# A change to a kernel

A Trainium2 kernel in raw Bass. Each change is traced through the code before it is run; then its result is given, and at the end why.

## The inputs

From the reference program:

~~~python
D_MODEL = 1024
BATCH = 1
SEQ = 512
DEPTH = 2
DEC_BATCH = 1
DEC_SEQ = 64
PAST_LEN = 1024
CHUNK = 64
N_PREV_CHUNKS = 8
N_BAND = N_PREV_CHUNKS + 1
BAND_ROWS = N_PREV_CHUNKS * CHUNK
D_MIX = D_MODEL
HEADS_A = 8
HEAD_DIM_A = 64
WIDTH_A = HEADS_A * HEAD_DIM_A
HEADS_R = 4
HEAD_DIM_R = 128
WIDTH_R = HEADS_R * HEAD_DIM_R
N_PROJ = 3 * WIDTH_A + 4 * WIDTH_R
REL_CLIP = 2 * CHUNK
D_FF = -(-8 * D_MODEL // (3 * 256)) * 256
ROPE_BASE = 10000.0
RMS_EPS = 1e-6
GN_EPS = 1e-5
NEG_INF = -1e30
kernel_name = "hybrid_band_attn_retention_stream_step"
_drawn_inputs = setup_inputs
def setup_inputs(seed: int = 0) -> dict:
    key = jax.random.key(seed)
    ks = jax.random.split(key, 16)
    a_rows = min(BAND_ROWS, PAST_LEN)
    nrm = lambda k, shape, s: jax.random.normal(k, shape, jnp.float32) * s
    return {
        "x_prompt": nrm(ks[0], (BATCH, SEQ, D_MODEL), 1.0),
        "x_sample": nrm(ks[1], (DEC_BATCH, DEC_SEQ, D_MODEL), 1.0),
        "cache_a_k": nrm(ks[2], (DEPTH, DEC_BATCH, a_rows, HEADS_A, HEAD_DIM_A), 1.0),
        "cache_a_v": nrm(ks[3], (DEPTH, DEC_BATCH, a_rows, HEADS_A, HEAD_DIM_A), 1.0),
        "state_ret": nrm(ks[4], (DEPTH, DEC_BATCH, HEADS_R, HEAD_DIM_R, HEAD_DIM_R), 0.5),
        "norm_mix": 1.0 + nrm(ks[5], (DEPTH, D_MODEL), 0.02),
        "w_in": nrm(ks[6], (DEPTH, D_MODEL, N_PROJ), D_MODEL ** -0.5),
        "q_norm": 1.0 + nrm(ks[7], (DEPTH, HEAD_DIM_A), 0.02),
        "k_norm": 1.0 + nrm(ks[8], (DEPTH, HEAD_DIM_A), 0.02),
        "rel_table": nrm(ks[9], (DEPTH, HEADS_A, 2 * REL_CLIP + 1), 0.1),
        "ret_norm": 1.0 + nrm(ks[10], (DEPTH, WIDTH_R), 0.02),
        "w_out": nrm(ks[11], (DEPTH, D_MIX, D_MODEL), D_MIX ** -0.5),
        "norm_ffn": 1.0 + nrm(ks[12], (DEPTH, D_MODEL), 0.02),
        "w_gate": nrm(ks[13], (DEPTH, D_MODEL, D_FF), D_MODEL ** -0.5),
        "w_up": nrm(ks[14], (DEPTH, D_MODEL, D_FF), D_MODEL ** -0.5),
        "w_down": nrm(ks[15], (DEPTH, D_FF, D_MODEL), D_FF ** -0.5),
    }
def setup_inputs(seed=0):
    import zlib
    import numpy as np
    out = dict(_drawn_inputs(seed))
    spreads = {}
    factors = {'q_norm': 8.0,
     'k_norm': 2.693,
     'rel_table': 4.834,
     'ret_norm': 4.476,
     'norm_ffn': 2.759,
     'cache_a_k': 8.0,
     'cache_a_v': 8.0}
    for name, (base, spread) in spreads.items():
        noise = np.random.default_rng([zlib.crc32(name.encode()), seed]).standard_normal(out[name].shape)
        drawn = base * np.exp(spread * noise) if base else spread * noise
        out[name] = __import__('jax').numpy.asarray(drawn.astype(out[name].dtype))
    for name, factor in factors.items():
        out[name] = (out[name] * factor).astype(out[name].dtype)
    return out
~~~

## The kernel

This version passes the check below. Parts that the changes do not touch are left out, as marked.

~~~python
import concourse.bass as bass
from concourse import mybir
from contextlib import ExitStack
F32 = mybir.dt.float32
F32R = mybir.dt.float32r
ALU = mybir.AluOpType
ACT = mybir.ActivationFunctionType
P = 128
DEPTH = 2
D = 1024
KD = D // P
SEQ, DEC, PAST = 512, 64, 1024
TOK = SEQ + DEC
HALF = TOK // 2
QT = SEQ // P
TT = QT + 1
HA, DA = 8, 64
HR, DR = 4, 128
WA, WR = HA * DA, HR * DR
# ... lines 20 to 24 left out
U_IN = (3 * WA + 4 * WR) // P
U_OUT = D // P
U_GROUP = 2 * FT + U_OUT
U_LAYER = U_IN + U_OUT + GROUPS * U_GROUP
RING = 2
STRIP = 5 * P
# ... lines 31 to 35 left out
C_ID = 0
# ... lines 37 to 47 left out
def tok(t):
    return slice(t * P, t * P + rows(t))
def rows(t):
    return P if t < QT else DEC
def backwards(ap, n):
    dims = [list(d) for d in ap.ap]
    step, count = dims[-1]
    assert count == n
    dims[-1] = [-step, n]
    return bass.AP(tensor=ap.tensor, offset=ap.offset + step * (n - 1), ap=dims)
def build(nc, x_prompt, x_sample, cache_k, cache_v, state_in, norm_mix, w_in, q_norm, k_norm, rel_table,
# ... lines 59 to 61 left out
    with ctx:
        ROW = TOK * 4
        base = (nc.sbuf_base + 31) // 32 * 32
        A_X = base
        A_MIX = A_X + KD * ROW
        A_SH = A_MIX + 2 * KD * ROW
# ... lines 68 to 74 left out
        mix = place("mix", [P, KD, 2, TOK], F32R, A_MIX)
        qk = place("qk", [P, 2 * WA // P, TOK], F32, A_SH)
        kc_tok = place("kc_tok", [P, QT, P], F32, A_SH)
        kc_t = place("kc_t", [P, SEQ], F32, A_SH + SEQ * 4)
        vc_tok = place("vc_tok", [P, RING, QT, P], F32, A_SH + 2 * SEQ * 4)
        q_rev = place("q_rev", [P, WA // P, TOK], F32, A_SH + 8 * ROW)
# ... lines 81 to 127 left out
        ps = ctx.enter_context(nc.psum_tensor("ps", [P, 8, 512], F32))
        def sem(name):
            return ctx.enter_context(nc.semaphore(name))
        raw_loaded = [sem(f"raw_loaded{s}") for s in range(RING)]
        hi_done, lo_done, w_used, evacuated = sem("hi_done"), sem("lo_done"), sem("w_used"), sem("evacuated")
# ... lines 133 to 139 stand in the diff
        rms_stat, rms_root, rms_inv, rms_bcast, rms_row = (sem(n) for n in (
            "rms_stat", "rms_root", "rms_inv", "rms_bcast", "rms_row"))
        rope_rows = sem("rope_rows")
        qk_stat, qk_root, qk_inv, qk_bcast, qk_normed = (sem(n) for n in (
            "qk_stat", "qk_root", "qk_inv", "qk_bcast", "qk_normed"))
        ret_ready, tok_ps, tok_evac, g_silu = (sem(n) for n in ("ret_ready", "tok_ps", "tok_evac", "g_silu"))
        ka_out, va_out = sem("ka_out"), sem("va_out")
        strip_loaded = [sem(f"strip_loaded{s}") for s in range(RING)]
        strip_masked = sem("strip_masked")
        kc_loaded = sem("kc_loaded")
        vc_loaded = [sem(f"vc_loaded{s}") for s in range(RING)]
        kct_ps, kct_evac = sem("kct_ps"), sem("kct_evac")
        s_ps, biased, exped, pt_ps, pt_evac, pv_done = (sem(n) for n in (
            "s_ps", "biased", "exped", "pt_ps", "pt_evac", "pv_done"))
        sums_inv, o_normed, ot_ps, ot_out, ot_hi, ot_lo = (sem(n) for n in (
            "sums_inv", "o_normed", "ot_ps", "ot_out", "ot_hi", "ot_lo"))
        dmask_loaded = [sem(f"dmask_loaded{s}") for s in range(RING)]
        state_loaded = sem("state_loaded")
        kd_ps, kd_evac, r_ps, decayed, sv_done, qd_ready = (sem(n) for n in (
            "kd_ps", "kd_evac", "r_ps", "decayed", "sv_done", "qd_ready"))
        bn_parts, bn_done, gn_root, gn_inv, gn_normed, or_ps, or_done, or_hi, or_lo = (sem(n) for n in (
            "bn_parts", "bn_done", "gn_root", "gn_inv", "gn_normed", "or_ps", "or_done", "or_hi", "or_lo"))
        st_ps, st_sum, st_swapped, st_done = (sem(n) for n in ("st_ps", "st_sum", "st_swapped", "st_done"))
        st_stored = [sem(f"st_stored{s}") for s in range(RING)]
        gate_silu, act_f, act_hi, act_lo = (sem(n) for n in ("gate_silu", "act_f", "act_hi", "act_lo"))
        passed = {e.engine: sem(f"passed_{i}") for i, e in enumerate((nc.gpsimd, nc.scalar, nc.vector, nc.tensor))}
        y_ps, y_copied, y_out = sem("y_ps"), sem("y_copied"), sem("y_out")
        block = ctx.enter_context(nc.Block())
        ident = cst[:, C_ID:C_ID + P]
# ... lines 169 to 177 left out
        def wait_apart(eng, *waits):
            for semaphore, count in waits:
                eng.wait_ge(semaphore, count)
            eng.sem_inc(passed[eng.engine], 1)
        FIRST_OUT = U_IN
        FIRST_FFN = U_IN + U_OUT
        DOWN = 2 * FT
        ITEMS_A = [(h, t) for h in range(HA) for t in range(TT)]
        ITEMS_R = [(h, t) for h in range(HR) for t in range(TT)]
        NA, NR = len(ITEMS_A), len(ITEMS_R)
        STEPS_A = NA + 4
        FIRST_HALF = 3 * WA // P
# ... lines 190 to 197 stand in the diff
        def half_bank(i):
            return i % 2 if i < FIRST_R else 6 + i % 2
        @block.sync
        def _(sp):
# ... lines 202 to 206 left out
            def load(slot, n, src, k):
                sp.wait_ge(hi_done, n + 1)
                sp.wait_ge(lo_done, n + 1)
                sp.dma_start(w_raw[:, slot, 0:k, :], src).then_inc(raw_loaded[slot], 16)
            with sp.Fori(0, DEPTH) as l:
# ... lines 212 to 221 left out
                sp.wait_ge(tok_evac, 3 * TT * l + TT)
# ... lines 223 to 247 left out
        def _(pool):
# ... lines 249 to 252 left out
            with pool.Fori(0, DEPTH) as l:
                def load_strip(h):
# ... lines 255 to 257 left out
                    src = bass.AP(tensor=window.tensor, offset=window.offset, ap=[[1, P], [1, STRIP]])
# ... lines 259 to 298 left out
                for h in range(HR):
# ... lines 300 to 302 left out
                    for i, dst in enumerate((ns_prompt, ns_sample)):
                        pool.dma_start(dst[l, 0, h], st_out[:, h % RING, i, :]).then_inc(st_stored[h % RING], 16)
        @block.scalar
        def _(eng):
            def hi(slot, count, n, k):
                eng.wait_ge(raw_loaded[slot], count)
                eng.wait_ge(w_used, n + 1)
                nc.scalar.activation(w_hi[:, slot, 0:k, :], w_raw[:, slot, 0:k, :], ACT.Copy).then_inc(hi_done, 1)
            def norm_in(l, which, dst, k):
                eng.wait_ge(evacuated, x_count(l, which) + k + 1)
                nc.scalar.activation(dst[:, k, 0, :], x[:, k, :], ACT.Copy,
                                     scale=gain[:, which * KD + k:which * KD + k + 1]).then_inc(h_hi, 1)
            def square_in(l, which, sq, k):
                eng.wait_ge(evacuated, x_count(l, which) + k + 1)
# ... lines 317 to 323 left out
            def tok_copy(l, group, dst, t):
                eng.wait_ge(tok_ps, 3 * TT * l + TT * group + t + 1)
                nc.scalar.activation(dst[0:rows(t), t, :], ps[0:rows(t), 4 + t % 4, :], ACT.Copy).then_inc(tok_evac, 1)
            for l in range(DEPTH):
# ... lines 328 to 330 left out
                for i, src in enumerate((q_norm, k_norm)):
                    for half in range(2):
# ... lines 333 to 341 stand in the diff
                unit_hi(0)
                eng.wait_ge(gain_cur, l + 1)
                for k in range(KD):
                    norm_in(l, 0, mix, k)
# ... lines 346 to 353 stand in the diff
                    eng.wait_ge(evacuated, U_LAYER * l + n + EV + 1)
                    nc.scalar.activation(mix_sq[:, n, :], qk[:, n, :], ACT.Square).then_inc(sq_done, 1)
                for n in range(9, 12):
                    unit_hi(n)
# ... lines 358 to 361 left out
                nc.scalar.activation(qk_root_col[:, SEQ:TOK], ps[0:16, 7, 0:DEC], ACT.Sqrt, scale=1.0 / DA,
                                     bias=cst[0:16, C_EPS:C_EPS + 1]).then_inc(qk_root, 1)
                unit_hi(12)
                def half_unit(i):
                    if i % 2 == 0:
                        unit_hi(FIRST_HALF + i // 2 + 1)
                for i in range(PRE):
                    half_unit(i)
                    if i == 0:
                        for t in range(TT):
                            tok_copy(l, 0, va, t)
                for t in range(TT):
# ... lines 374 to 390 stand in the diff
                        continue
                    h, t = ITEMS_A[k]
                    r, w = rows(t), P * (t + 1) if t < QT else TOK
                    if k >= 2 * TT:
                        eng.wait_ge(sums_inv, HA * l + h - 1)
                    eng.wait_ge(biased, NA * l + k + 1)
# ... lines 397 to 402 left out
                def attn_hi(p):
                    eng.wait_ge(w_used, U_LAYER * l + U_IN + RING)
                    eng.wait_ge(ot_out, HA // 2 * l + p + 1)
                    nc.scalar.activation(mix[:, p, 0, :], q_rev[:, p, :], ACT.Copy).then_inc(ot_hi, 1)
                def ret_keys(h):
# ... lines 408 to 410 left out
                    for t in range(TT):
                        bank, c = (0, P * t) if t < QT else (1, 0)
                        last = nc.scalar.activation(kd_tok[0:rows(t), h % 2, t, :], ps[0:rows(t), bank, c:c + P], ACT.Copy,
# ... lines 414 to 420 left out
                def gate_silu_of(h):
                    eng.wait_ge(evacuated, U_LAYER * l + U_IN - HR + h + EV + 1)
                    nc.scalar.activation(gate[:, h, :], gate[:, h, :], ACT.Silu).then_inc(g_silu, 1)
# ... lines 424 to 449 stand in the diff
                    def group_hi(i, s, k=KD):
                        hi(s, 8 * U_LAYER * l + 8 * i + (8 * (FIRST_FFN + U_GROUP * g - s) + 16),
                           U_LAYER * l + i + (FIRST_FFN + U_GROUP * g), k)
                    def silu(f):
                        eng.wait_ge(evacuated, U_LAYER * l + 2 * f + (FIRST_FFN + U_GROUP * g + EV + 1))
                        nc.scalar.activation(work[:, 0, :], work[:, 0, :], ACT.Silu).then_inc(gate_silu, 1)
                    def act_high(f):
                        wait_apart(eng, (act_f, GROUPS * FT * l + f + (FT * g + 1)))
                        nc.scalar.activation(act[:, bass.ds(f, 1), 0, :].rearrange("p a b -> p (a b)"), work[:, 2, :],
                                             ACT.Copy).then_inc(act_hi, 1)
# ... lines 460 to 489 left out
        def _(dve):
# ... lines 491 to 499 left out
            def norm_lo(l, which, dst, k):
                dve.wait_ge(h_hi, 2 * KD * l + which * KD + k + 1)
                nc.vector.scalar_tensor_tensor(dst[:, k, 1, :], x[:, k, :], gain[:, which * KD + k:which * KD + k + 1],
                                               dst[:, k, 0, :].bitcast(F32), ALU.mult, ALU.subtract).then_inc(h_lo, 1)
# ... lines 504 to 512 left out
            def rms_rows(l, which):
                dve.wait_ge(rms_bcast, 2 * l + which + 1)
                nc.vector.tensor_copy(row_f[:, 0:SEQ], ps[:, 7, :])
                nc.vector.tensor_copy(row_f[:, SEQ:TOK], ps[:, 6, P:P + DEC]).then_inc(rms_row, 1)
                dve.wait_ge(rms_row, 2 * l + which + 1)
            dve.sem_inc(lo_done, RING)
            dve.sem_inc(evacuated, RING)
# ... lines 520 to 528 left out
            for k in range(KD):
                b = 4 + 2 * (k % 2)
                if k == KD // 2:
                    dve.wait_ge(gains_ps, 1)
                    nc.vector.tensor_copy(gains[:, 0:DEPTH, :], cols).then_inc(gains_set, 1)
                    dve.wait_ge(gains_set, 1)
                    nc.vector.tensor_scalar(gains[:, 0:DEPTH, 2 * KD], cols[:, :, 2 * KD], -(DA ** -0.5), None,
                                            ALU.mult).then_inc(gains_set, 1)
# ... lines 537 to 544 stand in the diff
                dve.wait_ge(gain_cur, l + 1)
                unit_lo(0)
                for k in range(KD):
                    norm_lo(l, 0, mix, k)
# ... lines 549 to 556 stand in the diff
                unit_lo(3)
                projected(U_LAYER * l + 2)
                nc.vector.tensor_tensor(halves(qk[:, 2, :]), ps[:, 4:6, 0:HALF], halves(row_f[:]), ALU.mult).then_inc(evacuated, 1)
                dve.wait_ge(const_in, 32)
                for dst, table in ((rcos, cos), (rsin, sin)):
                    nc.vector.tensor_tensor(dst[:, 0:SEQ], row_f[:, 0:SEQ], table, ALU.mult)
                    last = nc.vector.tensor_tensor(dst[:, SEQ:TOK], row_f[:, SEQ:TOK], table[:, 0:DEC], ALU.mult)
# ... lines 564 to 572 left out
                def half_unit(i):
                    n, half = FIRST_HALF + i // 2, i % 2
                    c = slice(HALF * half, HALF * half + HALF)
                    bank = ps[:, half_bank(i), 0:HALF]
                    if half == 0:
                        unit_lo(n + 1)
                        dve.wait_ge(half_ps, UNITS_H * l + n - FIRST_HALF + 1)
                    else:
                        projected(U_LAYER * l + n)
                    out = evacuated if half else half_out
                    if n < FIRST_HALF + 8:
                        if i >= 2:
                            dve.wait_ge(ret_ready, 16 * l + i - 1)
                        dst, H = qk_ret[:, n - FIRST_HALF, c], P // 2
                        nc.vector.tensor_tensor(dst, bank, rcos[:, c], ALU.mult)
                        nc.vector.tensor_tensor(vt[0:H, 0, c], bank[H:P, :], rsin[H:P, c], ALU.mult)
                        nc.vector.tensor_tensor(vt[H:P, 0, c], bank[0:H, :], rsin[0:H, c], ALU.mult).then_inc(out, 1)
                        dve.wait_ge(*(out, U_LAYER * l + n + EV + 1) if half else (out, UNITS_H * l + n - FIRST_HALF + 1))
                        nc.vector.tensor_tensor(dst, dst, vt[:, 0, c], ALU.add).then_inc(ret_ready, 1)
                    else:
                        j = n - FIRST_HALF - 8
                        if i == 16 + half:
                            dve.wait_ge(ret_ready, 16 * l + 16)
                        dst = vt[:, j, c] if j < 4 else gate[:, j - 4, c]
                        nc.vector.tensor_tensor(dst, bank, row_f[:, c], ALU.mult).then_inc(out, 1)
                def qk_normalise(i):
# ... lines 599 to 601 left out
                    src = (qk[:, j, 0:SEQ], qk[:, j, SEQ:TOK])
                    if j < 4:
# ... lines 604 to 606 left out
                        dst = backwards(q_rev[:, j, SEQ:TOK], DEC)
                    else:
                        nc.vector.scalar_tensor_tensor(src[0], src[0], g, ps[:, b, :], ALU.mult, ALU.mult)
                        dst = src[1]
# ... lines 611 to 619 left out
                def add_bias(k):
                    h, t = ITEMS_A[k]
                    r, w = rows(t), P * (t + 1) if t < QT else TOK
                    waits = [(s_ps, NA * l + k + 1)]
                    if t == 0:
                        waits.append((strip_masked, HA * l + h + 1))
                    if k >= 3:
                        waits.append((pt_ps, NA * l + k - 2))
                    wait_apart(dve, *waits)
                    if t < QT:
                        src, bias = ps[:, 2 + t % 2, 0:w], strip[:, h % RING, STRIP - w:STRIP]
                        dst = work[:, k % 3, 0:w]
                    else:
                        src, bias = ps[0:r, 2:4, 0:HALF], halves(strip[P - DEC:P, h % RING, 0:TOK])
                        dst = halves(work[0:r, k % 3, :])
                    nc.vector.tensor_tensor_reduce(out=dst, in0=src, in1=bias, scale=1.0, scalar=3e38, op0=ALU.add,
                                                   op1=ALU.min, accum_out=least[0:r, k % 4:k % 4 + 1]).then_inc(biased, 1)
                def probs_out(k):
                    h, t = ITEMS_A[k]
                    dve.wait_ge(pt_ps, NA * l + k + 1)
                    if k >= 2:
                        dve.wait_ge(pv_done, NA * l + k - 1)
# ... lines 642 to 647 left out
                def head_normalise(h):
                    dve.wait_ge(exped, NA * l + TT * (h + 1))
                    nc.vector.reciprocal(rsum[:, h % 2, 0:QT], sums[:, h % 2, 0:QT])
                    nc.vector.reciprocal(rsum[0:DEC, h % 2, QT:TT], sums[0:DEC, h % 2, QT:TT]).then_inc(sums_inv, 1)
                    dve.wait_ge(sums_inv, HA * l + h + 1)
                    dve.wait_ge(pv_done, NA * l + TT * (h + 1))
                    p, c = h // 2, DA * (h % 2)
                    if p >= RING:
                        dve.wait_ge(ot_ps, HA // 2 * l + p - 1)
                    nc.vector.tensor_tensor(o_tok[:, p % 2, 0:QT, c:c + DA],
                                            ps[:, 6 + h % 2, 0:QT * DA].rearrange("p (t d) -> p t d", t=QT),
                                            rsum[:, h % 2, 0:QT].unsqueeze(2).to_broadcast([P, QT, DA]), ALU.mult)
                    nc.vector.tensor_scalar(o_tok[0:DEC, p % 2, QT, c:c + DA], ps[0:DEC, 6 + h % 2, QT * DA:TT * DA],
                                            rsum[0:DEC, h % 2, QT:TT], None, ALU.mult).then_inc(o_normed, 1)
                def attn_lo(p):
# ... lines 663 to 672 stand in the diff
                        probs_out(k - 2)
                def mask_scores(k):
# ... lines 675 to 677 left out
                    dve.wait_ge(r_ps, NR * l + k + 1)
                    if t == 0:
                        dve.wait_ge(dmask_loaded[h % RING], 16 * HR // RING * l + 16 * (h // RING + 1))
                    if k >= 3:
                        dve.wait_ge(sv_done, NR * l + k - 2)
                    nc.vector.tensor_tensor(work[0:r, k % 3, 0:w], ps[0:r, 2 + k % 2, 0:w], dmask[0:r, h % RING, c:c + w],
                                            ALU.mult).then_inc(decayed, 1)
                def query_decay(h):
                    dve.wait_ge(ret_ready, 16 * l + 16)
                    if h >= RING:
                        dve.wait_ge(sv_done, NR * l + TT * (h - RING + 1))
# ... lines 689 to 692 left out
                def group_stats(h):
                    dve.wait_ge(sv_done, NR * l + TT * (h + 1))
# ... lines 695 to 712 left out
                def gated(h):
                    dve.wait_ge(or_ps, HR * l + h + 1)
                    dve.wait_ge(st_ps, HR * l + min(h + 2, HR))
                    dve.wait_ge(g_silu, HR * l + h + 1)
                    g = gain[:, 2 * KD + 2 + h:2 * KD + 3 + h]
                    nc.vector.scalar_tensor_tensor(gate[:, h, 0:SEQ], ps[:, 0, :], g, gate[:, h, 0:SEQ], ALU.mult, ALU.mult)
                    nc.vector.scalar_tensor_tensor(gate[:, h, SEQ:TOK], ps[:, 1, 0:DEC], g, gate[:, h, SEQ:TOK],
                                                   ALU.mult, ALU.mult).then_inc(or_done, 1)
                def gated_lo(h):
                    dve.wait_ge(or_hi, HR * l + h + 1)
                    nc.vector.tensor_tensor(mix[:, 4 + h, 1, :], gate[:, h, :], mix[:, 4 + h, 0, :].bitcast(F32), ALU.subtract).then_inc(or_lo, 1)
                def states(h):
                    H = P // 2
# ... lines 726 to 740 left out
                        last = nc.vector.scalar_tensor_tensor(st_out[:, h % RING, i, :], st_tmp[:, i, :], cst[:, c:c + 1],
                                                              st_swap[:, i, :], ALU.mult, ALU.add)
# ... lines 743 to 774 stand in the diff
                    if c > 1:
                        add_square(l, 1, ffn_sq, c - 1)
# ... lines 777 to 780 left out
                for g in range(GROUPS):
# ... lines 782 to 786 left out
                    def product(f):
                        dve.wait_ge(gate_silu, GROUPS * FT * l + f + (FT * g + 1))
                        dve.wait_ge(evacuated, U_LAYER * l + 2 * f + (first + 1 + EV + 1))
# ... lines 790 to 828 left out
                        group_lo(U_GROUP, 0)
                    add_to_x(U_LAYER * l + first + DOWN + U_OUT - 1, 1, U_OUT - 1)
# ... lines 831 to 836 stand in the diff
                    pe.wait_ge(evacuated, n + EV - 1)
                    bank = 2 * slot
                for k in range(nk):
                    if ready:
# ... lines 841 to 851 stand in the diff
                pe.wait_ge(sq_sum, (KD - 1) * (2 * l + which + 1))
                for t in range(TT):
                    last = nc.tensor.matmul(ps[0:rows(t), 6, t:t + 1], sq[:, 0, tok(t)], cst[:, C_ONE:C_ONE + 1],
                                            start=True, stop=True)
                last.then_inc(rms_stat, 1)
            def rms_spread(l, which):
                pe.wait_ge(rms_inv, 2 * l + which + 1)
                for t in range(TT):
                    r = rows(t)
                    dst = ps[:, 7, tok(t)] if t < QT else ps[:, 6, P:P + DEC]
                    last = nc.tensor.transpose(dst, inv[0:r, t:t + 1].to_broadcast([r, P]), ident[0:r, 0:r])
                last.then_inc(rms_bcast, 1)
            def to_tokens(l, group, tiles):
                for t in range(TT):
                    if t == 4:
                        wait_apart(pe, (tok_evac, 3 * TT * l + TT * group + 1))
# ... lines 868 to 870 left out
            pe.sem_inc(w_used, RING)
            pe.wait_ge(ident_in, 16)
            for k in range(KD):
                b = 4 + 2 * (k % 2)
                if k == KD // 2:
                    pe.wait_ge(gains_in, 16 * 7 * DEPTH)
                    n = DEPTH * GAINS
                    nc.tensor.transpose(ps[:, 0, 0:n], gain_rows, ident[0:n, 0:n]).then_inc(gains_ps, 1)
                if k % (KD // 2) == 0:
# ... lines 880 to 885 stand in the diff
                    last = nc.tensor.transpose(dst, stage[0:r, t, P * k:P * k + P], ident[0:r, 0:r])
# ... lines 887 to 892 stand in the diff
                def mix_ready(k):
                    pe.wait_ge(h_lo, 2 * KD * l + k + 1)
# ... lines 895 to 912 left out
                def half_unit(i):
                    n, half = FIRST_HALF + i // 2, i % 2
                    if half == 0:
                        pe.wait_ge(lo_done, U_LAYER * l + n + RING + 1)
                    if i < 2:
                        pe.wait_ge(evacuated, U_LAYER * l + n - 2 + EV + 1)
                    elif half == 0:
                        pe.wait_ge(half_out, UNITS_H * l + n - FIRST_HALF)
                    else:
                        pe.wait_ge(evacuated, U_LAYER * l + n - 1 + EV + 1)
                    for k in range(KD):
                        for j, (w, part) in enumerate(PASSES):
                            last = nc.tensor.matmul(ps[:, half_bank(i), 0:HALF], w[:, n % 2, k, :],
                                                    mix[:, k, part, HALF * half:HALF * half + HALF],
                                                    start=k == 0 and j == 0, stop=k == KD - 1 and j == 2)
                    last.then_inc(w_used if half else half_ps, 1)
# ... lines 929 to 935 left out
                for i in range(PRE):
                    half_unit(i)
                    if i == 0:
                        pe.wait_ge(evacuated, U_LAYER * l + 11 + EV + 1)
                        pe.wait_ge(qk_root, l + 1)
                        to_tokens(l, 0, vt)
                    elif i <= 4:
                        if i == 1:
                            pe.wait_ge(qk_inv, l + 1)
                            pe.wait_ge(tok_evac, 3 * TT * l + TT)
                        spread_roots(2 * i - 2)
                        spread_roots(2 * i - 1)
                pe.wait_ge(qk_normed, 8 * l + 8)
                to_tokens(l, 1, qk[:, 4:8, :])
# ... lines 950 to 958 stand in the diff
                    hr = head_rows(h)
                    q, keys = q_rev[hr, h // 2, tok(t)], qk[hr, 4 + h // 2, :]
                    waits = []
                    if t in (0, QT) and k:
# ... lines 963 to 972 stand in the diff
                        nc.tensor.matmul(ps[:, 2 + t % 2, 0:P * (t + 1)], q, keys[:, 0:P * (t + 1)],
                                         start=True, stop=True).then_inc(s_ps, 1)
                    else:
                        wait_apart(pe, *waits)
                        cached = kc_t[hr, :]
                        nc.tensor.matmul(ps[0:DEC, 2, 0:HALF], q, cached[:, 0:HALF], start=True, stop=True)
                        nc.tensor.matmul(ps[0:DEC, 3, 0:SEQ - HALF], q, cached[:, HALF:SEQ], start=True, stop=True)
                        nc.tensor.matmul(ps[0:DEC, 3, SEQ - HALF:HALF], q, keys[:, SEQ:TOK],
                                         start=True, stop=True).then_inc(s_ps, 1)
                def probs(k):
                    h, t = ITEMS_A[k]
                    waits = [(exped, NA * l + k + 1)]
                    if k >= 2:
                        waits.append((pt_evac, NA * l + k - 1))
                    wait_apart(pe, *waits)
                    b, src = 4 + k % 2, work[:, k % 3, :]
                    if t < QT:
                        for s in range(t + 1):
                            last = nc.tensor.transpose(ps[:, b, P * s:P * s + P], src[:, P * s:P * s + P], ident)
                    else:
                        idr = ident[0:DEC, 0:DEC]
                        for s in range(QT):
                            nc.tensor.transpose(ps[:, b, DEC * s:DEC * s + DEC], src[0:DEC, P * s:P * s + P], idr)
                        last = nc.tensor.transpose(ps[0:DEC, b, QT * DEC:TT * DEC], src[0:DEC, SEQ:TOK], idr)
                    last.then_inc(pt_ps, 1)
                def values(k):
                    h, t = ITEMS_A[k]
                    b, c, src = 6 + h % 2, DA * h, pt[:, k % 2, :]
# ... lines 1001 to 1006 stand in the diff
                                                    start=s == 0, stop=s == t)
                    else:
                        p = h // 2
                        pe.wait_ge(vc_loaded[p % RING], 16 * (HA // 2 // RING) * l + 16 * (p // RING + 1))
                        vc = vc_tok[:, p % RING, :, :]
                        out = ps[0:DEC, b, QT * DA:TT * DA]
                        for s in range(QT):
                            nc.tensor.matmul(out, src[:, DEC * s:DEC * s + DEC], vc[:, s, DA * (h % 2):DA * (h % 2) + DA],
                                             start=s == 0, stop=False)
                        last = nc.tensor.matmul(out, src[0:DEC, QT * DEC:TT * DEC], va[0:DEC, QT, c:c + DA],
                                                start=False, stop=True)
# ... lines 1018 to 1027 stand in the diff
                for k in range(STEPS_A):
                    if k in AT_A:
                        half_unit(PRE + AT_A.index(k))
                    if k % (2 * TT) == 0 and k < NA:
                        cache_keys(k // (2 * TT))
                    if k < NA:
                        scores(k)
                    if 0 <= k - 2 < NA:
                        probs(k - 2)
                    if 0 <= k - 3 < NA:
                        values(k - 3)
# ... lines 1039 to 1045 stand in the diff
                        pe.wait_ge(or_done, HR * l + h - 1)
                    if h:
                        pe.wait_ge(st_sum, HR * l + h)
                    for t in range(TT):
                        dst = ps[:, 0, tok(t)] if t < QT else ps[0:DEC, 1, 0:P]
                        last = nc.tensor.transpose(dst, qk_ret[:, 4 + h, tok(t)], ident)
                    last.then_inc(kd_ps, 1)
                def ret_scores(k):
                    h, t = ITEMS_R[k]
                    if k >= 2:
                        wait_apart(pe, (decayed, NR * l + k - 1))
# ... lines 1057 to 1064 left out
                def ret_values(k):
                    h, t = ITEMS_R[k]
                    pe.wait_ge(decayed, NR * l + k + 1)
# ... lines 1068 to 1074 left out
                    else:
# ... lines 1076 to 1078 left out
                        else:
                            pe.wait_ge(or_done, HR * l + h)
# ... lines 1081 to 1095 left out
                def ret_out(h):
                    pe.wait_ge(gn_normed, HR * l + h + 1)
                    pe.wait_ge(st_sum, HR * l + h + 1)
                    for t in range(TT):
                        r = rows(t)
                        dst = ps[:, 0, tok(t)] if t < QT else ps[:, 1, 0:DEC]
                        last = nc.tensor.transpose(dst, o_tok[0:r, h % 2, t, :], ident[0:r, 0:r])
                    last.then_inc(or_ps, 1)
                pe.wait_ge(ot_out, HA // 2 * l + HA // 2)
# ... lines 1105 to 1111 stand in the diff
                    if i == 0 and h < HR:
                        ret_keys(h)
                    if k < NR:
                        ret_scores(k)
                    if 0 <= k - 2 < NR:
                        ret_values(k - 2)
                    if i == 4 and h >= 1:
                        ret_out(h - 1)
                    if i == 4 and h < HR:
                        ret_states(h)
                def mixed(k):
                    if k < 4:
                        pe.wait_ge(ot_lo, HA // 2 * l + k + 1)
# ... lines 1125 to 1133 stand in the diff
                        unit(U_LAYER * l + c + (FIRST_OUT + s), s, KD, mix)
                def ffn_ready(k):
                    pe.wait_ge(h_lo, 2 * KD * l + KD + k + 1)
                for g in range(GROUPS):
                    first = FIRST_FFN + U_GROUP * g
                    if g == 0:
                        unit(U_LAYER * l + first, 0, KD, ffn, ffn_ready)
                        rms_sums(l, 1, ffn_sq)
                        unit(U_LAYER * l + first + 1, 1, KD, ffn, midway=lambda: rms_spread(l, 1))
# ... lines 1143 to 1153 left out
            pe.wait_ge(evacuated, DEPTH * U_LAYER + EV)
# ... lines 1155 to 1166 left out
def tables():
    import numpy as np
    half = DR // 2
# ... lines 1170 to 1198 left out
    return c.astype(np.float32), np.repeat(np.eye(16, dtype=np.float32), DA, axis=1), decay.astype(np.float32)
# ... lines 1200 to 1216 left out
~~~

## The check

Each version is built for the chip and then run in the instruction-level simulator with its race detector on. The run must end, and the outputs must be finite and agree with the reference within bounds. A version can fail by a data race, a semaphore race, a deadlock, NaN or inf, wrong values, a read of memory that it has not written, or a refusal by the build. The simulator fills memory that was never written with NaN and refuses most reads of bytes that still belong to an earlier tile.

## Change 1, to the kernel above

~~~diff
--- before.py
+++ after.py
@@ -133,7 +133,7 @@
         ident_in, const_in, gains_in, gains_ps, gains_set, gain_cur = (sem(n) for n in (
             "ident_in", "const_in", "gains_in", "gains_ps", "gains_set", "gain_cur"))
         rel_in, line_made, line_out = sem("rel_in"), sem("line_made"), sem("line_out")
-        x_ps = sem("x_ps")
+        x_ps, x_tail = sem("x_ps"), sem("x_tail")
         x_in = [sem(f"x_in{s}") for s in range(2)]
         h_hi, h_lo, sq_done, sq_sum = sem("h_hi"), sem("h_lo"), sem("sq_done"), sem("sq_sum")
         half_ps, half_out = sem("half_ps"), sem("half_out")
@@ -190,8 +190,8 @@
         UNITS_H = U_IN - FIRST_HALF
         PRE = 6
         STEPS_R = NR + TT
-        AT_A = [k for k in range(NA) if k % 10 in (0, 3, 4, 7)] + [NA, NA + 2]
-        AT_R = [k for k in range(NR - 2) if k % TT in (0, TT - 1) and k > 1 and k < NR - TT + 1] + [NR + 2, NR + 3]
+        AT_A = [k for k in range(NA) if k % TT in (0, TT - 1)] + [NA, NA + 2]
+        AT_R = [k for k in range(1, NR + 1) if k % TT in (0, TT - 1)]
         FIRST_R = PRE + len(AT_A)
         assert FIRST_R + len(AT_R) == 2 * UNITS_H and FIRST_R == 2 * (UNITS_H - HR)
         NORM_ORDER = [j + 4 * i for j in range(4) for i in range(2)]
@@ -333,9 +333,14 @@
                         eng.dma_start(gain_rows[r + 2 * KD + i:r + 2 * KD + i + 1, DA * half:DA * half + DA],
                                        src[l:l + 1, :]).then_inc(gains_in, 16)
                 eng.dma_start(gain_rows[r + 2 * KD + 2:r + GAINS, :], ret_norm[l].rearrange("(k p) -> k p", p=P)).then_inc(gains_in, 16)
+            eng.sem_inc(hi_done, RING)
+            for k in range(KD):
+                eng.wait_ge(x_ps, k + 1)
+                nc.scalar.activation(x[:, k, SEQ:TOK], ps[:, 5 + 2 * (k % 2), 0:DEC], ACT.Copy).then_inc(x_tail, 1)
+            eng.wait_ge(x_tail, KD)
+            eng.wait_ge(raw_loaded[0], 16)
             eng.dma_start(cst[:, P:C_ALL], const[:, P:C_ALL]).then_inc(const_in, 16)
             eng.dma_start(spread[:], spread_in).then_inc(const_in, 16)
-            eng.sem_inc(hi_done, RING)
             with eng.Fori(0, DEPTH) as l:
                 def unit_hi(n, k=KD):
                     hi(n % 2, 16 * (U_LAYER // 2) * l + 16 * (n // 2 + 1), U_LAYER * l + n, k)
@@ -346,8 +351,8 @@
                 unit_hi(1)
                 for k in range(KD):
                     square_in(l, 0, mix_sq, k)
+                unit_hi(2)
                 rms_sqrt(l, 0)
-                unit_hi(2)
                 for n in range(8):
                     if n >= 2:
                         unit_hi(n + 1)
@@ -374,17 +379,17 @@
                     tok_copy(l, 1, vr, t)
                 def cache_keys(p):
                     eng.wait_ge(kct_ps, HA // 2 * l + p + 1)
-                    nc.scalar.activation(kc_t[:], ps[:, 3, :], ACT.Copy).then_inc(kct_evac, 1)
+                    nc.scalar.activation(kc_t[:], ps[:, 6, :], ACT.Copy).then_inc(kct_evac, 1)
                 def attn_out(p):
                     eng.wait_ge(ot_ps, HA // 2 * l + p + 1)
                     nc.scalar.activation(q_rev[:, p, 0:SEQ].rearrange("p (t q) -> p t q", t=QT),
-                                         backwards(ps[:, 2, :].rearrange("p (t q) -> p t q", t=QT), P), ACT.Copy)
-                    nc.scalar.activation(q_rev[:, p, SEQ:TOK], backwards(ps[:, 3, 0:DEC], DEC), ACT.Copy).then_inc(ot_out, 1)
+                                         backwards(ps[:, 7, :].rearrange("p (t q) -> p t q", t=QT), P), ACT.Copy)
+                    nc.scalar.activation(q_rev[:, p, SEQ:TOK], backwards(ps[:, 2, 0:DEC], DEC), ACT.Copy).then_inc(ot_out, 1)
                 for k in range(STEPS_A + 1):
+                    if k >= 14 and (k - 14) % 10 == 0:
+                        attn_out((k - 14) // 10)
                     if k in AT_A:
                         half_unit(PRE + AT_A.index(k))
-                    if k >= 14 and (k - 14) % 10 == 0:
-                        attn_out((k - 14) // 10)
                     if k % 10 == 0 and k < NA:
                         cache_keys(k // 10)
                     if k >= NA:
@@ -424,26 +429,29 @@
                 def ret_hi(h):
                     eng.wait_ge(or_done, HR * l + h + 1)
                     nc.scalar.activation(mix[:, 4 + h, 0, :], gate[:, h, :], ACT.Copy).then_inc(or_hi, 1)
-                for k in range(STEPS_R + 1):
+                for k in range(NR + 3):
                     h, i = k // TT, k % TT
                     if k in AT_R:
                         half_unit(FIRST_R + AT_R.index(k))
                     if i == 0 and h < HR:
                         ret_keys(h)
-                    if i == 1 and 1 <= h < HR:
+                    if i == 1 and h >= 1:
                         gate_silu_of(h - 1)
+                    if i == 1 and h == HR:
+                        for p in range(HA // 2):
+                            attn_hi(p)
                     if i == 2 and h >= 1:
                         group_root(h - 1)
-                gate_silu_of(HR - 1)
-                for p in range(HA // 2):
-                    attn_hi(p)
-                for h in range(HR):
+                for h in range(HR - 1):
                     ret_hi(h)
+                unit_hi(FIRST_OUT + 1)
+                ret_hi(HR - 1)
                 eng.wait_ge(va_out, 32 * l + 32)
                 for s in range(RING):
                     eng.wait_ge(st_stored[s], 2 * 16 * HR // RING * l + 2 * 16 * HR // RING)
                 for c in range(U_OUT):
-                    unit_hi(FIRST_OUT + c + 1)
+                    if c:
+                        unit_hi(FIRST_OUT + c + 1)
                     norm_in(l, 1, ffn, c)
                     square_in(l, 1, ffn_sq, c)
                 for g in range(GROUPS):
@@ -537,8 +545,7 @@
                     dve.wait_ge(gains_set, 2)
                     nc.vector.tensor_copy(gain[:], gains[:, 0, :]).then_inc(gain_cur, 1)
                 dve.wait_ge(x_ps, k + 1)
-                nc.vector.tensor_copy(x[:, k, 0:SEQ], ps[:, b, :])
-                nc.vector.tensor_copy(x[:, k, SEQ:TOK], ps[:, b + 1, 0:DEC]).then_inc(evacuated, 1)
+                nc.vector.tensor_copy(x[:, k, 0:SEQ], ps[:, b, :]).then_inc(evacuated, 1)
             with dve.Fori(0, DEPTH) as l:
                 def unit_lo(n, k=KD):
                     lo(n % 2, U_LAYER * l + n, k)
@@ -549,8 +556,8 @@
                 unit_lo(1)
                 for k in range(1, KD):
                     add_square(l, 0, mix_sq, k)
+                unit_lo(2)
                 rms_invert(l, 0)
-                unit_lo(2)
                 rms_rows(l, 0)
                 for n in range(2):
                     scaled(U_LAYER * l + n, n % 2, qk[:, n, :])
@@ -663,10 +670,10 @@
                     dve.wait_ge(ot_hi, HA // 2 * l + p + 1)
                     nc.vector.tensor_tensor(mix[:, p, 1, :], q_rev[:, p, :], mix[:, p, 0, :].bitcast(F32), ALU.subtract).then_inc(ot_lo, 1)
                 for k in range(STEPS_A):
+                    if k >= 8 and (k - 8) % 5 == 0 and (k - 8) // 5 < HA:
+                        head_normalise((k - 8) // 5)
                     if k in AT_A:
                         half_unit(PRE + AT_A.index(k))
-                    if k >= 8 and (k - 8) % 5 == 0 and (k - 8) // 5 < HA:
-                        head_normalise((k - 8) // 5)
                     if k < NA:
                         add_bias(k)
                     if 0 <= k - 2 < NA:
@@ -743,32 +750,40 @@
                     last.then_inc(st_done, 1)
                 dve.wait_ge(state_loaded, 16 * l + 16)
                 dve.wait_ge(pt_ps, NA * l + NA)
-                for k in range(STEPS_R + 1):
+                for k in range(NR + 4):
                     h, i = k // TT, k % TT
-                    if k in AT_R:
-                        half_unit(FIRST_R + AT_R.index(k))
                     if i == 0 and h >= 2:
                         gated(h - 2)
                     if i == 0 and 1 <= h <= HR:
                         states(h - 1)
+                    if k in AT_R:
+                        half_unit(FIRST_R + AT_R.index(k))
                     if i == 0 and h < HR:
                         query_decay(h)
                     if k < NR:
                         mask_scores(k)
+                    if i == 1 and h == HR:
+                        for p in range(2):
+                            attn_lo(p)
                     if i == 2 and 1 <= h <= HR:
                         group_stats(h - 1)
                     if i == 3 and 1 <= h <= HR:
+                        if h == HR:
+                            attn_lo(2)
                         group_normalise(h - 1)
-                for p in range(HA // 2):
-                    attn_lo(p)
-                for h in range(HR):
+                attn_lo(3)
+                for h in range(HR - 1):
                     gated_lo(h)
+                unit_lo(FIRST_OUT + 1)
+                gated(HR - 1)
+                gated_lo(HR - 1)
                 def add_to_x(n, s, c):
                     projected(n)
                     xc = x[:, bass.ds(c, 1), :].rearrange("p o (a b) -> p (o a) b", a=2)
                     nc.vector.tensor_tensor(xc, dense(s), xc, ALU.add).then_inc(evacuated, 1)
                 for c in range(U_OUT):
-                    unit_lo(FIRST_OUT + c + 1)
+                    if c:
+                        unit_lo(FIRST_OUT + c + 1)
                     add_to_x(U_LAYER * l + FIRST_OUT + c, c % 2 if c else 3, c)
                     if c:
                         norm_lo(l, 1, ffn, c - 1)
@@ -831,6 +846,13 @@
         @block.tensor
         def _(pe):
             PASSES = ((w_hi, 0), (w_hi, 1), (w_lo, 0))
+            def passes(bank, slot, k, nk, src):
+                for i, (w, part) in enumerate(PASSES):
+                    for half in range(2):
+                        last = nc.tensor.matmul(ps[:, bank + half, 0:HALF], w[:, slot, k, :],
+                                                src[:, k, part, HALF * half:HALF * half + HALF],
+                                                start=k == 0 and i == 0, stop=k == nk - 1 and i == 2)
+                return last
             def unit(n, slot, nk, src, ready=None, bank=None, midway=None):
                 pe.wait_ge(lo_done, n + RING + 1)
                 if bank is None:
@@ -841,11 +863,7 @@
                         ready(k)
                     if midway and k == nk // 2:
                         midway()
-                    for i, (w, part) in enumerate(PASSES):
-                        for half in range(2):
-                            last = nc.tensor.matmul(ps[:, bank + half, 0:HALF], w[:, slot, k, :],
-                                                    src[:, k, part, HALF * half:HALF * half + HALF],
-                                                    start=k == 0 and i == 0, stop=k == nk - 1 and i == 2)
+                    last = passes(bank, slot, k, nk, src)
                 last.then_inc(w_used, 1)
             def rms_sums(l, which, sq):
                 pe.wait_ge(const_in, 32)
@@ -880,6 +898,7 @@
                     pe.wait_ge(x_in[k // (KD // 2)], 32)
                 if k >= 2:
                     pe.wait_ge(evacuated, RING + k - 1)
+                    pe.wait_ge(x_tail, k - 1)
                 for t in range(TT):
                     r = rows(t)
                     dst = ps[:, b, tok(t)] if t < QT else ps[:, b + 1, 0:DEC]
@@ -887,6 +906,7 @@
                 last.then_inc(x_ps, 1)
             pe.wait_ge(gains_set, 2)
             pe.wait_ge(evacuated, EV)
+            pe.wait_ge(x_tail, KD)
             with pe.Fori(0, DEPTH) as l:
                 def in_unit(n, slot, ready=None):
                     unit(U_LAYER * l + n, slot, KD, mix, ready)
@@ -950,9 +970,12 @@
                 def cache_keys(p):
                     pe.wait_ge(kc_loaded, 16 * (HA // 2) * l + 16 * (p + 1))
                     if p:
-                        pe.wait_ge(biased, NA * l + 2 * TT * p)
+                        pe.wait_ge(s_ps, NA * l + 2 * TT * p)
+                        pe.wait_ge(o_normed, HA * l + 2 * p - 1)
+                    else:
+                        pe.wait_ge(tok_evac, 3 * TT * l + 2 * TT)
                     for t in range(QT):
-                        last = nc.tensor.transpose(ps[:, 3, P * t:P * t + P], kc_tok[:, t, :], ident)
+                        last = nc.tensor.transpose(ps[:, 6, P * t:P * t + P], kc_tok[:, t, :], ident)
                     last.then_inc(kct_ps, 1)
                 def scores(k):
                     h, t = ITEMS_A[k]
@@ -963,10 +986,10 @@
                         waits.append((biased, NA * l + k))
                     elif k >= 2:
                         waits.append((biased, NA * l + k - 1))
-                    if t == 1 and h % 2 == 0:
+                    if t == QT and h % 2 == 0:
                         waits.append((kct_evac, HA // 2 * l + h // 2 + 1))
-                    if t == QT and h and h % 2 == 0:
-                        waits.append((ot_out, HA // 2 * l + h // 2))
+                        if h:
+                            waits.append((ot_out, HA // 2 * l + h // 2))
                     if t < QT:
                         for semaphore, count in waits:
                             pe.wait_ge(semaphore, count)
@@ -1001,6 +1024,10 @@
                     pe.wait_ge(pt_evac, NA * l + k + 1)
                     if t == 0 and h >= 2:
                         pe.wait_ge(o_normed, HA * l + h - 1)
+                    if t == 0 and h % 2 == 0:
+                        pe.wait_ge(kct_evac, HA // 2 * l + h // 2 + 1)
+                    if t == 0 and h % 2 and h > 1:
+                        pe.wait_ge(ot_out, HA // 2 * l + h // 2)
                     if t < QT:
                         for s in range(t + 1):
                             last = nc.tensor.matmul(ps[:, b, DA * t:DA * t + DA], src[:, P * s:P * s + P], va[:, s, c:c + DA],
@@ -1018,10 +1045,10 @@
                     last.then_inc(pv_done, 1)
                 def pair_out(p):
                     pe.wait_ge(o_normed, HA * l + 2 * p + 2)
-                    pe.wait_ge(biased, NA * l + min(2 * TT * (p + 1) + QT, NA))
+                    pe.wait_ge(biased, NA * l + min(2 * TT * (p + 1) + QT - 1, NA))
                     for t in range(TT):
                         r = rows(t)
-                        dst = ps[:, 2, tok(t)] if t < QT else ps[:, 3, 0:DEC]
+                        dst = ps[:, 7, tok(t)] if t < QT else ps[:, 2, 0:DEC]
                         last = nc.tensor.transpose(dst, o_tok[0:r, p % 2, t, :], ident[0:r, 0:r])
                     last.then_inc(ot_ps, 1)
                 pe.wait_ge(evacuated, U_LAYER * l + FIRST_HALF + EV)
@@ -1039,7 +1066,7 @@
                     if k >= 13 and (k - 13) % 10 == 0:
                         pair_out((k - 13) // 10)
                 pe.wait_ge(evacuated, U_LAYER * l + U_IN - HR + EV)
-                pe.wait_ge(o_normed, HA * l + HA)
+                pe.wait_ge(ot_out, HA // 2 * l + HA // 2)
                 to_tokens(l, 2, vt)
                 def ret_keys(h):
                     if h >= 2:
@@ -1105,7 +1132,7 @@
                 pe.wait_ge(tok_evac, 3 * TT * l + 3 * TT)
                 pe.wait_ge(ret_ready, 16 * l + 16)
                 pe.wait_ge(state_loaded, 16 * l + 16)
-                for k in range(STEPS_R):
+                for k in range(NR + 2):
                     h, i = k // TT, k % TT
                     if k in AT_R:
                         half_unit(FIRST_R + AT_R.index(k))
@@ -1125,9 +1152,20 @@
                     else:
                         pe.wait_ge(or_lo, HR * l + k - 3)
                 pe.wait_ge(evacuated, U_LAYER * l + U_IN + EV)
-                unit(U_LAYER * l + FIRST_OUT, 0, KD, mix, mixed, bank=6)
-                pe.wait_ge(or_done, HR * l + HR)
-                unit(U_LAYER * l + FIRST_OUT + 1, 1, KD, mix)
+                pe.wait_ge(lo_done, U_LAYER * l + FIRST_OUT + RING + 1)
+                for k in range(KD - 1):
+                    mixed(k)
+                    if k == 4:
+                        ret_out(HR - 1)
+                    passes(6, 0, k, KD, mix)
+                pe.wait_ge(lo_done, U_LAYER * l + FIRST_OUT + RING + 2)
+                pe.wait_ge(decayed, NR * l + NR)
+                for k in range(KD - 1):
+                    passes(2, 1, k, KD, mix)
+                mixed(KD - 1)
+                passes(6, 0, KD - 1, KD, mix).then_inc(w_used, 1)
+                passes(2, 1, KD - 1, KD, mix).then_inc(w_used, 1)
+                wait_apart(pe, (or_done, HR * l + HR))
                 with pe.Fori(1, U_OUT // 2) as c2:
                     c = 2 * c2
                     for s in range(2):
~~~

### Trace

1. The diff in order.
 - It adds semaphore `x_tail`.
 - It redraws `AT_A` and `AT_R`.
 - ScalarE: start-up copies of `x[:, k, SEQ:TOK]` from bank 5 or 7. The `cst`/`spread` DMAs now follow `raw_loaded[0] >= 16`, and `sem_inc(hi_done)` moves up.
 - ScalarE: `unit_hi(2)` goes before `rms_sqrt`. Cached keys are read from bank 6 (was 3). Attention output is read from banks 7 and 2 (was 2 and 3), ahead of the half unit.
 - ScalarE retention loop runs NR+3 trips, with `attn_hi` inside; `unit_hi(FIRST_OUT+1)` comes before `ret_hi(3)`.
 - VectorE: start-up copies only the first 512 columns. `unit_lo(2)`, `head_normalise` and retention `half_unit` move; `attn_lo`, `gated(3)` and `unit_lo(29)` are re-placed; NR+4 trips.
 - TensorE: helper `passes`; `x_tail` waits; new or changed waits in `cache_keys`, `scores`, `values`, `pair_out` and before `to_tokens(l, 2, vt)`; NR+2 trips; output units 28 and 29 interleaved, with `ret_out(3)` inside.

2. Schedule counts. U_IN = 3584/128 = 28, so UNITS_H = 16. New `AT_A` is 0, 4, 5, 9, ..., 35, 39 (16 entries) plus 40 and 42, which is 18. FIRST_R = 24 = 2*(16-4). New `AT_R` is 4, 5, 9, 10, 14, 15, 19, 20, which is 8, and 24+8 = 32. Both assertions hold. TensorE's last retention trip is 21, ScalarE's 22 and VectorE's 23, so k = 20 is reached on all three.

3. Start-up tail. For k=2, TensorE rewrites banks 4 and 5. It waits `evacuated >= 3` (first copy, bank 4) and `x_tail >= 1` (ScalarE's read of bank 5). For k=7 it waits `x_tail >= 6`, covering k=5 on bank 7. VectorE reads bank 4 or 6 and ScalarE 5 or 7, so no bank is shared. Who orders the tail before its readers? ScalarE waits `x_tail, KD` before the layer loop. VectorE's `norm_lo` reads `x[:, k, :]` only after `h_hi`, which ScalarE raises later. TensorE also waits `x_tail, KD`. Closed.

4. Can `raw_loaded[0] >= 16` hang? The first weight load needs `hi_done >= 1` and `lo_done >= 1`. ScalarE's `sem_inc(hi_done, RING)` is now ahead of this wait, and VectorE does its own before the x loop. The gain DMAs that the k=4 transpose needs are issued earlier still. TensorE still waits `const_in, 32` before using the constants in `rms_sums`. The start of SP's stream is left out; the printed `load` has no wait on constants. No cycle is visible.

5. `unit_hi(2)` before `rms_sqrt`. It needs `w_used` = 3, meaning unit 0 finished. Unit 0 needs only weights and `mix`, both produced earlier on each engine. All squares are issued before it too, so `rms_sums` is not starved. VectorE's `unit_lo(2)` likewise follows every `add_square`. It closes.

6. Attention half units. i = 6+2m runs at k=5m and i = 7+2m at 5m+4. For i=8 (n=16, k=5), ScalarE's `unit_hi(17)` needs unit 15, finished by TensorE's i=7 at k=4. TensorE's i=8 needs `half_out` of i=6 from k=0. For i=22 at k=40 the previous odd half is at 39; i=23 at 42 needs evacuation of i=21. Each of these dependences points to an earlier trip. Each ten trips still hold four halves, so the weight loads keep their rate. SP's interleaving with cache loads is left out.

7. `cache_keys(p)` into bank 6. For p=0 it waits `tok_evac >= 10` in layer 0, so ScalarE has finished all group-1 reads of banks 4 to 7. For p=1 at k=10 it waits `s_ps >= 10`: every reader of old `kc_t` is complete before `kct_ps` lets ScalarE overwrite it. It also waits `o_normed >= 1`: head 0, last user of bank 6, was normalised at VectorE's k=8. Next writer of bank 6 is `values` of head 2, t=0, at k=13, with `kct_evac >= 2`. For p=3, `o_normed >= 5` covers head 4 (k=28), and head 6 waits `kct_evac >= 4`. Head 1 or 5 meanwhile is in bank 7.

8. Is `kc_t` read too early now that the t==1 wait has gone? Tiles t<QT read `keys` from `qk`. Only t==QT reads `cached`, and for even h that branch waits `kct_evac`; odd h follows on the same queue. Banks 2 and 3 at k=0 and 1 are free after `qk_normed, 8*l+8` and `evacuated, U_LAYER*l+FIRST_HALF+EV`. Closed.

9. `pair_out(0)` at k=13 writes banks 7 and 2. `o_normed >= 2` frees bank 7 of head 1 (VectorE's k=13, before `add_bias(13)`). `biased >= 13` covers item 12, t=2, last in bank 2; item 13 is t=3 in bank 3. Is the reduced count one short? No: item 13 never touches bank 2. Its next writer is item 14, t=QT, h=2, with `ot_out >= 1`. ScalarE meets that at the head of k=14, before waiting for item 14's bias. Bank 7's next writer is head 3, t=0, at k=18, also `ot_out >= 1`. Head 7 at k=38 waits `ot_out >= 3`, given at k=34. For the last pair `biased` is 40, and `ot_out` = 4 precedes `to_tokens(l, 2, vt)`. ScalarE serves it at k=44 before any group-2 copy. No cycle and no shared bank.

10. Moving `head_normalise` changes nothing: its trips are 8, 13, ..., 43, and none is in `AT_A`.

11. Retention. i=24 at k=4 uses bank 6, free after `tok_evac` 3*TT. i=31 at k=20 needs evacuation of unit 26 from k=15. `gate_silu_of(3)` at ScalarE's k=21 needs unit 27 from VectorE's k=20. `gated(2)` at k=20 uses silu 3 from k=16. Moving `states(h-1)` ahead of the odd half unit delays only a read of bank 7, and TensorE's `ret_keys` waits on precisely that `st_sum`. `group_root(3)` at 22 fits `group_stats(3)` at 22 and `group_normalise(3)` at 23. `ret_values` and `ret_states` are partly left out, but `gated(2)` still precedes `states(3)` as before.

12. Is `mix` overwritten while unit 27 reads it? `attn_hi` waits `w_used >= U_LAYER*l + 30`, all 28 input units, and TensorE's last half is at k=20. `attn_lo` follows `ot_hi`, and `ret_hi` follows on ScalarE. Closed.

13. Output units. TensorE runs k=0..3 on `ot_lo` 1..4; VectorE gives these at 21, 23 and after its loop. k=4 needs `or_lo` 1 from `gated_lo(0)`, whose `or_done` is from k=10. Then `ret_out(3)` needs `gn_normed` 4 (trip 23) and `st_sum` 4 (trip 20). VectorE's `gated(3)` sits after `unit_lo(29)`, which needs ScalarE's `unit_hi(29)`; that needs only unit 27 used and `or_done` 3. `or_ps` 4 then releases `gated(3)`, ScalarE's `ret_hi(3)`, `gated_lo(3)` and `mixed(7)`. The chain is acyclic.

14. Banks there. Unit 28 accumulates in 6 and 7, unit 29 in 2 and 3; the transposes go to 0 and 1. The Trainium skill's PSUM page says a starting matmul clears bits only in its own bank and written quadrants, so the open groups do not disturb each other. `start` is true once per bank, at k=0, i=0. Banks 2 and 3 are free by `decayed, NR` and `ot_out`. The dropped wait `evacuated, n+EV-1` for n=29 equals 28+EV, exactly the preceding `U_IN + EV` wait. `w_used` rises once per unit in order, since the skill's TensorE page says matmuls complete in program order. `dense(3)` and slot 1 match banks 6 and 2. `or_done` 4 precedes unit 30 in banks 0 and 1.

15. `unit_hi` and `unit_lo` of 29 run once, and `if c:` skips the repeat; c=1..7 gives 30..36 as before. `ffn` writes still follow `va_out`, `st_stored` and unit 28's evacuation.

16. No fault is found. The riskiest new access is the bank 2 write in `pair_out`; `biased` at 13 before it and `ot_out` before item 14 close it. Remaining doubt lies in the omitted SP and retention lines. The forecast is a pass.

Verdict before the run: it passes the check (chance of passing: 87 in 100).

### Result

The version passed the check.

## Why change 1 passed

A near version failed with a data race:

~~~text
PsumBankConflict: PSUM bank conflict (core 0): PE WRITE(ps) and the earlier Activation READ(ps) both use PSUM bank 6, partitions 0-31, and nothing orders them: the earlier instruction is Activation instruction #76 and engine PE is only synchronized with Activation instructions through #74.
Prior Instruction I-780 : ACT Activation wait:S[tok_ps]>=R[Activation_tmp_777] out=[dt.float32@vr_59_set+1024:[[2560, 128], [1, 512]]] in=[dt.float32@ps_set+3072:[[4096, 128], [1, 512]], 0, 1, 0] func=ActivationFunctionType.Copy  update:S[tok_evac]++1
[cut]
~~~

From that version to this one:

~~~diff
--- before.py
+++ after.py
@@ -973,4 +973,6 @@
                         pe.wait_ge(s_ps, NA * l + 2 * TT * p)
                         pe.wait_ge(o_normed, HA * l + 2 * p - 1)
+                    else:
+                        pe.wait_ge(tok_evac, 3 * TT * l + 2 * TT)
                     for t in range(QT):
                         last = nc.tensor.transpose(ps[:, 6, P * t:P * t + P], kc_tok[:, t, :], ident)
~~~

The easiest place to break was the first trip of `cache_keys`. This change moves its transposes from bank 3 to `ps[:, 6, P * t:P * t + P]`. Just before the attention loop, ScalarE empties the second token group with `tok_copy(l, 1, vr, t)`, whose t=2 copy reads bank 4+2 = 6. Before the attention loop, TensorE's only other printed wait on that group's copies is in `to_tokens`: `3 * TT * l + TT * group + 1`, which is 6 in the first layer and covers only t=0.

The near version lacked the `else` wait. Its message names an Activation read at `ps_set+3072` (6*512, bank 6) written to `vr` at +1024 (t=2), instruction #76. TensorE was ordered only through #74, two copies back, which is t=0. The TensorE instruction is cut; it is likely the p=0 transpose.

`pe.wait_ge(tok_evac, 3 * TT * l + 2 * TT)` requires 10 in the first layer, so all five copies are finished. For p>0, `s_ps` and `o_normed` order the reuse.

The earlier kernel put these keys in bank 3. Its first attention write to bank 6 was `values`, held behind ScalarE's later exponentials.

The deciding rule is the message's: a PSUM bank shared by two engines must be ordered. The Trainium skill's PSUM page agrees and reports a collision error on the chip; neither version was run there.

The trace in hindsight. The forecast was right. Step 7 decided it: it closed the bank 6 write with `tok_evac` at 10, the wait the near version lacked.

Step 5 is false in "Unit 0 needs only weights and `mix`": `unit` also waits `evacuated, n + EV - 1`, which is already met at that point. Step 13 is false in "that needs only unit 27 used and `or_done` 3": `hi` also waits `raw_loaded[slot]`, and that load waits for unit 27's `hi_done` and `lo_done`. Neither adds a cycle.

Steps 4, 6 and 11 leaned on left-out SP or retention lines. The pass settles those doubts for the simulator only.

To carry over. When a TensorE write moves to another PSUM bank, find the last read of that bank by another engine and check that the count waited for covers that very read, on the first trip as well as the steady ones.
